# A change to a kernel

A Trainium2 kernel in raw Bass. Each change is traced through the code before it is run; then its result is given, and at the end why.

## The inputs

From the reference program:

~~~python
D_MODEL = 1024
BATCH = 1
SEQ = 512
DEPTH = 1
GRID_W = 64
CTX_LEN = 256
MIX_W = D_MODEL
NA_HEADS = 8
NA_HEAD_DIM = 64
NA_W = NA_HEADS * NA_HEAD_DIM
NA_KH = 8
NA_KW = 16
SGU_GROUPS = 8
SGU_W = MIX_W - NA_W
SGU_GROUP_DIM = SGU_W // SGU_GROUPS
SGU_CHUNK = 128
IN_COLS = 3 * NA_W + 2 * SGU_W
N_GROUPS = 4
EXPERTS_PER_GROUP = 4
N_EXPERTS = N_GROUPS * EXPERTS_PER_GROUP
TOP_K = 2
D_EXPERT = D_MODEL // 2
N_MOD = 6
EPS = 1e-6
DEPTH_2 = 2
D_MIX = D_MODEL
D_CONV = D_MIX // 4
D_LRU = D_MIX // 4
D_ATTN = D_MIX // 2
CONV_KERNEL = 31
LRU_HEADS = 4
LRU_HEAD_DIM = D_LRU // LRU_HEADS
LRU_CONV = 4
LRU_C = 8.0
HEAD_DIM = 64
N_Q_HEADS = D_ATTN // HEAD_DIM
N_KV_HEADS = 2
GQA_REP = N_Q_HEADS // N_KV_HEADS
KV_DIM = N_KV_HEADS * HEAD_DIM
WINDOW = 128
BLOCK = 128
REL_BUCKETS = 32
REL_MAX_DIST = 128
D_FF = 2816
ALPHA = (2.0 * DEPTH_2) ** 0.25
BETA = (8.0 * DEPTH_2) ** -0.25
LN_EPS = 1e-5
D_IN = 2 * D_CONV + 2 * D_LRU + D_ATTN + 2 * KV_DIM
def setup_inputs(seed=0):
    out = dict(first_inputs(seed))
    for name, value in second_inputs(seed + 1).items():
        if name != "x":
            out[name + "_2"] = value
    return out
def setup_inputs(seed=0):
    import zlib
    import numpy as np
    out = dict(_drawn_inputs(seed))
    spreads = {}
    factors = {'q_gain': 8.0,
     'k_gain': 8.0,
     'rpb': 8.0,
     'sgu_ln': 200.0,
     'sgu_b': 200.0,
     'out_gain': 16.587,
     'rg_b': 200.0,
     're_b': 200.0,
     'conv_dw_b_2': 8.0,
     'conv_ln_g_2': 3.138,
     'conv_ln_b_2': 8.0,
     'lru_conv_b_2': 3.857,
     'lru_ba_2': 64.0,
     'lru_bx_2': 31.638,
     'attn_sinks_2': 23.436,
     'rg_w': 2.889,
     're_w': 3.533,
     'w1': 2.746,
     'rel_bias_2': 2.782}
    for name, (base, spread) in spreads.items():
        noise = np.random.default_rng([zlib.crc32(name.encode()), seed]).standard_normal(out[name].shape)
        drawn = base * np.exp(spread * noise) if base else spread * noise
        out[name] = __import__('jax').numpy.asarray(drawn.astype(out[name].dtype))
    for name, factor in factors.items():
        out[name] = (out[name] * factor).astype(out[name].dtype)
    return out
~~~

## The kernel

This version passes the check below. Parts that the changes do not touch are left out, as marked.

~~~python
import concourse.bass as bass
from concourse import mybir
from contextlib import ExitStack
import numpy as np
import math
f32 = mybir.dt.float32
f32r = mybir.dt.float32r
ALU = mybir.AluOpType
ACT = mybir.ActivationFunctionType
AX = mybir.AxisListType
ds = bass.ds
P = 128
SEQ = 512
D = 1024
KC = D // P
TB = SEQ // P
HALF = 512
# ... lines 18 to 27 left out
N_LAYER = 2 * N_FFN + N_MIN + N_MOUT
# ... lines 29 to 32 left out
QH = 8
BAND = 2 * P
# ... lines 35 to 37 left out
DIST = 3 * P
CTX = 256
CB_ = CTX // P
EPS = 1e-6
NCOL = 5
NB_ROWS = 8
GRID = 64
# ... lines 45 to 47 left out
GROUPS, EPG, EXPERTS = 4, 4, 16
D_EXP = 512
MAX_BLOCKS = 23
N_WIN = 4 * 7
AW = 512
AN = D // AW
N_FIRST = N_WIN + 8
class Tile:
    def __init__(self, at, pairs=0):
        self.at, self.pairs, self.slot = at, pairs, at % 2
    def plus(self, n):
        return self.at + n + 2 * self.pairs
    def loads(self):
        return 16 * (self.at // 2 + 1) + 16 * self.pairs
class DistanceRows:
    def __init__(self, nc, sb, sem, A, PS):
        self.nc, self.A, self.PS = nc, A, PS
        self.rows = nc.dram_tensor("dist_rows", [QH, P, DIST], f32, kind="Internal").ap()
# ... lines 66 to 85 stand in the diff
    pass
def shared(nc, ctx):
    S = Shared()
    sb = lambda n, shape, dt=f32: ctx.enter_context(nc.sbuf_tensor(n, shape, dt))
    sem = lambda n: ctx.enter_context(nc.semaphore(n))
    S.xtok = sb("xtok", [P, TB, D])
    S.xT_hi = sb("xT_hi", [P, KC, SEQ], f32r)
    S.xT_lo = sb("xT_lo", [P, KC, SEQ], f32r)
    S.raw = sb("w_raw", [P, 2, D])
    S.whi = sb("w_part_hi", [P, 2, D], f32r)
    S.wlo = sb("w_part_lo", [P, 2, D], f32r)
    S.ident = sb("identity", [P, P])
    S.PS = ctx.enter_context(nc.psum_tensor("PS", [P, 8, 512], f32))
    S.w_loaded = [sem("w_loaded0"), sem("w_loaded1")]
    S.w_hi, S.w_lo, S.w_used = sem("w_hi_ready"), sem("w_lo_ready"), sem("w_used")
    return S
def first_block(nc, ctx0, S, A, stop=None):
    xtok, xT_hi, xT_lo, raw, whi, wlo, ident, PS = S.xtok, S.xT_hi, S.xT_lo, S.raw, S.whi, S.wlo, S.ident, S.PS
# ... lines 104 to 106 left out
    def sem(n):
        own_sems.append(nc.alloc_semaphore(n))
        return own_sems[-1]
    def sb(c, n, shape, dt=f32):
        return c.enter_context(nc.sbuf_tensor(n, shape, dt))
    def load_tile(sp, t, src):
        if t.plus(-1) > 0:
            sp.wait_ge(w_lo, t.plus(-1))
        sp.dma_start(raw[:, t.slot, :].rearrange("p (a n) -> p a n", n=src.shape[-1]), src).then_inc(w_loaded[t.slot], 16)
    def split_hi(t):
        nc.scalar.wait_ge(w_loaded[t.slot], t.loads())
        if t.plus(-1) > 0:
            nc.scalar.wait_ge(w_used, t.plus(-1))
        nc.scalar.activation(whi[:, t.slot, :], raw[:, t.slot, :], ACT.Copy).then_inc(w_hi, 1)
    def split_lo(t):
        nc.vector.wait_ge(w_hi, t.plus(1))
        nc.vector.tensor_tensor(wlo[:, t.slot, :], raw[:, t.slot, :], whi[:, t.slot, :].bitcast(f32), ALU.subtract).then_inc(w_lo, 1)
    def product(out, a, a_at, b, b_at, first, last):
        nc.tensor.matmul(out, a[0][a_at], b[0][b_at], start=first, stop=False)
        nc.tensor.matmul(out, a[0][a_at], b[1][b_at], start=False, stop=False)
        return nc.tensor.matmul(out, a[1][a_at], b[0][b_at], start=False, stop=last)
    W = (whi, wlo)
    XT = (xT_hi, xT_lo)
# ... lines 130 to 158 left out
    turns = [("f", 0, 0), ("f", 1, 1), ("r", 3, shf_new), ("r", 4, scf_new), ("r", 5, gf_new), ("r", 2, ga_row)]
    with nc.Block() as block:
# ... lines 161 to 175 left out
        def _(pool):
            nc.gpsimd.memset(rpad[:, :], 0.0)
            nc.gpsimd.memset(eps6[:, :], EPS)
            pool.drain().then_inc(s_rps, 1)
# ... lines 180 to 205 left out
        def _(dve):
            dve.wait_ge(s_cb, 1)
            nc.vector.tensor_copy(scb[:, :, :], sc2[:, :, 0:1].to_broadcast([P, KC, P])).then_inc(s_scb, 1)
            for n, (kind, sec, dst) in enumerate(turns):
                for h in range(AN):
# ... lines 211 to 222 left out
                    if 0 < i <= 2 * AN:
                        k = i - 1
                        dve.wait_ge(s_mtr, k + 1)
                        at = slice(k % AN * (AW // P), (k % AN + 1) * (AW // P))
# ... lines 227 to 280 left out
    HC = (hc_hi, hc_lo)
    def chunk(i):
        kc, of_ctx = i % KC, i // KC
        src = PS[:, 4 + kc // 2, kc % 2 * CTX:(kc % 2 + 1) * CTX] if of_ctx else PS[:, kc, :]
# ... lines 285 to 287 left out
        src, b, s, (hi, _), full = chunk(i)
# ... lines 289 to 293 left out
        nc.scalar.activation(hi, src, ACT.Identity, bias=b, scale=s).then_inc(hi1, 1)
    def modulate_dve(dve, i):
        src, b, s, (hi, lo), full = chunk(i)
# ... lines 297 to 308 left out
    with nc.Block() as block:
        @block.sync
        def _(sp):
            w_in_tile = lambda n: load_tile(sp, Tile(n), A["w_in"][0, n % 4 * 2 * P:(n % 4 + 1) * 2 * P, cols[n // 4] * HALF:(cols[n // 4] + 1) * HALF].rearrange("(k p) n -> p k n", p=P))
            w_in_tile(0)
            w_in_tile(1)
            sp.dma_start(xn[:, TB:, :], A["ctx"][0].rearrange("(b p) d -> p b d", p=P)).then_inc(s_ctx, 16)
            sp.dma_start(ln_row[:, :], A["sgu_ln"][0].partition_broadcast(P)).then_inc(s_row, 16)
            sp.dma_start(qk_gain[:, :], A["qk_gainT"]).then_inc(s_row, 16)
            for n in range(2, N_WIN):
                w_in_tile(n)
        @block.gpsimd
        def _(pool):
# ... lines 322 to 328 left out
            for up in range(2):
                at = slice(up * GRID, (up + 1) * GRID)
# ... lines 331 to 334 left out
        def _(pe):
# ... lines 336 to 342 left out
            for n in range(N_WIN):
# ... lines 344 to 359 left out
                src, nb = (XT, TB) if g < NCOL else (HC, CB_)
# ... lines 361 to 366 left out
        def _(act):
# ... lines 368 to 379 left out
            for g in range(7):
# ... lines 381 to 396 left out
                d, fn = dst[g]
# ... lines 398 to 478 left out
    with nc.Block() as block:
        @block.sync
        def _(sp):
            sp.dma_start(wsT[:, :, :], A["sgu_wT"]).then_inc(s_w, 16)
            sp.dma_start(bsT[:, :], A["sgu_bT"]).then_inc(s_w, 16)
# ... lines 484 to 503 left out
        def _(act):
            for c in range(4):
                act.wait_ge(tq, 2 * c + 1)
                nc.scalar.activation(qT[:, c, :], PS[:, c, :], ACT.Copy, scale=qk_gain[:, 0:1]).then_inc(ev3, 1)
                act.wait_ge(tq, 2 * c + 2)
                nc.scalar.activation(kT[:, c, 0:SEQ], PS[:, 4 + c, :], ACT.Copy).then_inc(ev3, 1)
            for c in range(4):
                act.wait_ge(tq, 8 + c + 1)
                nc.scalar.activation(kT[:, c, SEQ:], PS[:, c, 0:CTX], ACT.Copy).then_inc(ev3, 1)
# ... lines 513 to 516 left out
            nc.scalar.activation(ssum[:, 0:TB], ssum[:, 0:TB], ACT.Sqrt, bias=eps6[:, 0:1], scale=1.0 / HALF).then_inc(sgr, 1)
        @block.vector
        def _(dve):
            for h in range(8):
                dve.wait_ge(sg, h // 2 * 2 + 2)
                u = ug[:, :, h * HD:(h + 1) * HD]
                nc.vector.scalar_tensor_tensor(u, PS[:, 4 + h // 2, (h % 2) * 256:(h % 2 + 1) * 256].rearrange("p (b d) -> p b d", d=HD), bsT[:, h:h + 1], u, ALU.add, ALU.mult).then_inc(so, 1)
            dve.wait_ge(sgr, 1)
            nc.vector.reciprocal(ssum[:, 0:TB], ssum[:, 0:TB])
            dve.drain()
            for b in range(TB):
                nc.vector.tensor_scalar(ug[:, b, :], ug[:, b, :], ssum[:, b:b + 1], None, ALU.mult)
    att = ExitStack()
# ... lines 530 to 532 left out
    flat_hi, flat_lo = (t[:, :, :].rearrange("p k n -> p (k n)") for t in (xT_hi, xT_lo))
# ... lines 534 to 539 left out
    pT = spare[:, 2 * NK:4 * NK].rearrange("p (s j q) -> p s j q", s=2, q=P)
    mx = sb(att, "row_max1", [P, 2, 2])
    nmx = sb(att, "neg_max1", [P, 2])
    dn = sb(att, "row_sum1", [P, 2, 2])
    rdn = sb(att, "row_inv1", [P, 4])
# ... lines 545 to 551 stand in the diff
        @block.gpsimd
        def _(pool):
# ... lines 554 to 567 stand in the diff
                    ch, p, b, s = unit(w)
                    if w % (2 * TB) == 0:
                        pe.wait_ge(a_st, HPI * c + ch + 1)
                    if w >= 2:
                        pe.wait_ge(a_pr, n + w - 1)
                    h, at = 2 * ch + p, slice(b * P, (b + 1) * P)
# ... lines 574 to 602 left out
        def _(act):
            with act.Fori(0, 4 // HPI) as c:
# ... lines 605 to 617 left out
                for w in range(UNITS):
# ... lines 619 to 622 left out
                    act.wait_ge(a_tr, n + w + 1)
                    if w >= 2:
                        act.wait_ge(a_o, n + w - 1)
                    nc.scalar.activation(pT[:, w % 2, 0:4, :].rearrange("p j q -> p (j q)"), PS[:, 4, :], ACT.Copy).then_inc(a_pt, 1)
# ... lines 627 to 632 stand in the diff
                    for p in range(2):
                        V.tensor_copy(k_hi[own[1 - p], 2 * ch + p, :].unsqueeze(1), kT[own[p], ds(HPI * c + ch, 1), :])
                    dve.wait_ge(a_q, HPI * c + ch + 1)
                    for p in range(2):
                        h, cc = 2 * ch + p, ds(HPI * c + ch, 1)
# ... lines 638 to 659 left out
                def finish(w):
                    ch, p, b, s = unit(w)
                    dve.wait_ge(a_o, n + w + 1)
                    V.tensor_scalar(ona[:, b, ds((2 * (HPI * c + ch) + p) * HD, HD)], PS[:, 6 + s, 0:HD], rdn[:, w % 4:w % 4 + 1], None, ALU.mult).then_inc(a_oo, 1)
# ... lines 664 to 678 left out
    with nc.Block() as block:
        @block.sync
        def _(sp):
            for n in range(8):
                half, kp = n // 4, n % 4
                load_tile(sp, Tile(N_WIN + n), A["w_out"][0, kp * 2 * P:(kp + 1) * 2 * P, half * HALF:(half + 1) * HALF].rearrange("(k p) n -> p k n", p=P))
# ... lines 685 to 731 left out
        def _(pe):
            for i in range(KC):
                kc = (i + 4) % KC
                src = ug if kc >= 4 else ona
# ... lines 736 to 757 left out
    moe = ExitStack()
    hf = sb(moe, "h_ffn", [P, TB, D])
    slots = sb(moe, "slots", [P, 2, TB])
    slot_i = sb(moe, "slot_index", [P, 2, TB], mybir.dt.int32)
# ... lines 762 to 767 stand in the diff
    hfT = sb(rt, "hfT", [P, KC, SEQ])
    rw = sb(rt, "router_w", [P, KC, 20])
    rb = sb(rt, "router_b", [P, 20])
    lower = sb(rt, "before", [P, P])
    ones = sb(rt, "ones_rt", [P, P])
    first4 = sb(rt, "first4", [P, 4])
    jrow = sb(rt, "block_numbers", [P, 24])
    lg = sb(rt, "logits", [P, TB, 20])
# ... lines 776 to 782 stand in the diff
    with nc.Block() as block:
        @block.sync
        def _(sp):
            for k, row in enumerate((shf_row, scf_row)):
                sp.dma_start(row[:, :], late_rows[k, :].partition_broadcast(P)).then_inc(late_loaded, 16)
            for d, n in ((rw[:, :, :], "router_w"), (lower[:, :], "before"), (first4[:, :], "first4"), (jrow[:, :], "jrow")):
                sp.dma_start(d, A[n]).then_inc(q_ld, 16)
# ... lines 790 to 795 stand in the diff
            nc.gpsimd.memset(r16[:, 5, 0, :], 1.0)
            pool.drain().then_inc(q_x, 1)
        @block.scalar
        def _(act):
            for b in range(TB):
                nc.scalar.activation(hfT[:, 2 * b:2 * b + 2, :].rearrange("p a n -> p (a n)"), xtok[:, b, :], ACT.Square, accum_out=ssum[:, b:b + 1])
            act.drain()
            nc.scalar.activation(ssum[:, 0:TB], ssum[:, 0:TB], ACT.Sqrt, bias=eps6[:, 0:1], scale=1.0 / D).then_inc(q_ss, 1)
            for kc in range(0, KC, 2):
                act.wait_ge(q_tr, kc + 1)
                nc.scalar.activation(hfT[:, kc, :], PS[:, kc, :], ACT.Copy).then_inc(q_ev, 1)
            act.wait_ge(q_e1, 1)
            nc.scalar.activation(r4[:, 1, :, :], r4[:, 0, :, :], ACT.Exp).then_inc(q_e2, 1)
            act.wait_ge(q_e1, 2)
            nc.scalar.activation(r1[:, 6, :], r1[:, 5, :], ACT.Exp).then_inc(q_e2, 1)
# ... lines 811 to 834 left out
        def _(dve):
            V = nc.vector
            TT, TS = V.tensor_tensor, V.tensor_scalar
            dr = dve.drain
# ... lines 839 to 845 left out
            for b in range(TB):
                TT(hf[:, b, :], hf[:, b, :], shf_row[:, :], ALU.add).then_inc(q_n, 1)
            for kc in range(1, KC, 2):
                dve.wait_ge(q_tr, kc + 1)
# ... lines 850 to 855 stand in the diff
            b4 = lambda a: a.unsqueeze(2).to_broadcast([P, TB, 4])
            def first_max(src, top, hot, t):
                V.tensor_reduce(top, src, AX.X, ALU.max)
                dr()
# ... lines 860 to 869 left out
            dr().then_inc(q_e1, 1)
# ... lines 871 to 884 left out
            dr().then_inc(q_e1, 1)
# ... lines 886 to 890 left out
            dr().then_inc(q_m, 1)
# ... lines 892 to 896 left out
            dr()
            V.reciprocal(gates[:, 0, :], r1[:, 8, :])
            dr()
            TT(gates[:, 1, :], gates[:, 0, :], r1[:, 6, :], ALU.mult)
# ... lines 901 to 919 stand in the diff
                dr()
# ... lines 921 to 942 stand in the diff
    sl = sb(ex, "silu_e", [P, D_EXP])
    hid = sb(ex, "hidden_e", [P, D_EXP])
# ... lines 945 to 1003 stand in the diff
                pe.wait_ge(e_xs, 16 * n)
# ... lines 1005 to 1110 stand in the diff
            pool.wait_ge(e_all, 1)
# ... lines 1112 to 1127 stand in the diff
                dve.drain()
                V.scalar_tensor_tensor(xtok[:, b, :], yB[:, b, :], gates[:, 1, b:b + 1], xtok[:, b, :], ALU.mult, ALU.add)
    fn.close()
    moe.close()
    ctx.close()
    nc.clear_and_free_semaphores(own_sems)
    nc.all_engine_barrier()
def second_block(nc, ctx, T0, S, A):
    xtok, xT_hi, xT_lo, raw, whi, wlo, ident, PS = S.xtok, S.xT_hi, S.xT_lo, S.raw, S.whi, S.wlo, S.ident, S.PS
    w_loaded, w_hi, w_lo, w_used = S.w_loaded, S.w_hi, S.w_lo, S.w_used
    def sem(n):
        return ctx.enter_context(nc.semaphore(n))
    def sb(c, n, shape, dt=f32):
        return c.enter_context(nc.sbuf_tensor(n, shape, dt))
    def load_tile(sp, t, src):
        sp.wait_ge(w_lo, t.plus(-1))
        sp.dma_start(raw[:, t.slot, :].rearrange("p (a n) -> p a n", n=src.shape[-1]), src).then_inc(w_loaded[t.slot], 16)
    def split_hi(t):
        nc.scalar.wait_ge(w_loaded[t.slot], t.loads())
        nc.scalar.wait_ge(w_used, t.plus(-1))
        nc.scalar.activation(whi[:, t.slot, :], raw[:, t.slot, :], ACT.Copy).then_inc(w_hi, 1)
    def split_lo(t):
        nc.vector.wait_ge(w_hi, t.plus(1))
        nc.vector.tensor_tensor(wlo[:, t.slot, :], raw[:, t.slot, :], whi[:, t.slot, :].bitcast(f32), ALU.subtract).then_inc(w_lo, 1)
    def product(out, a, a_at, b, b_at, first, last):
        nc.tensor.matmul(out, a[0][a_at], b[0][b_at], start=first, stop=False)
        nc.tensor.matmul(out, a[0][a_at], b[1][b_at], start=False, stop=False)
        return nc.tensor.matmul(out, a[1][a_at], b[0][b_at], start=False, stop=last)
    W = (whi, wlo)
    XT = (xT_hi, xT_lo)
# ... lines 1158 to 1166 left out
    def half_sums(bank, h):
        def of(b):
            at = xtok[:, b, h * HALF:(h + 1) * HALF]
# ... lines 1170 to 1227 left out
        def _(pool):
            nc.gpsimd.memset(eps[:, :], LN_EPS)
# ... lines 1230 to 1238 left out
    class Ahead:
        def __init__(self, tiles, src):
            self.tiles, self.src = tiles, src
# ... lines 1242 to 1244 left out
        def hi(self, i):
            if self.tiles:
                split_hi(self.tiles[i])
        def lo(self, i):
            if self.tiles:
                split_lo(self.tiles[i])
    def ffn(j, l, T, T_next):
# ... lines 1252 to 1254 left out
        with ExitStack() as c:
            h_hi = sb(c, f"h_hi{j}", [P, FC, SEQ], f32r)
            h_lo = sb(c, f"h_lo{j}", [P, FC, SEQ], f32r)
            silu = sb(c, f"silu{j}", [P, 2, SEQ])
            hsum = sb(c, f"hsum{j}", [P, 2, SEQ])
            H = (h_hi, h_lo)
            with nc.Block() as block:
# ... lines 1262 to 1316 left out
                def _(dve):
# ... lines 1318 to 1321 left out
                    for kc in range(KC):
                        dve.wait_ge(f["hi_ready"], v * KC + kc + 1)
                        src = PS[:, kc, :] if j == 0 else tmp[:, kc % 2, :]
# ... lines 1325 to 1359 left out
                def _(pool):
                    if j == 1:
                        residual_affine(pool, 3 * l + 2, f["tr_done"], KC * (v + 1))
                        pool.wait_ge(rows_loaded, 96 * (l + 1))
                        pool.wait_ge(odd_normalised, 2 * l + 1)
                        affine(nc.gpsimd, 1)
# ... lines 1366 to 1408 left out
        def _(pool):
            nc.gpsimd.memset(ones_ch[:, :], 1.0 / 256.0)
    def mixer(l, T, T_next):
# ... lines 1412 to 1415 left out
        with ExitStack() as c:
# ... lines 1417 to 1620 left out
            with nc.Block() as block:
                @block.sync
                def _(sp):
                    ahead_out.load(sp)
                @block.gpsimd
                def _(pool):
                    pool.wait_ge(m["tanh_out"], l + 1)
                    nc.gpsimd.tensor_tensor(xc[:, :, :], xc[:, :, :], i_g[:, :, :], ALU.mult)
                    pool.drain()
                    nc.gpsimd.tensor_scalar(i_g[:, :, :], th[:, :, :], 1.0, None, ALU.add).then_inc(m["divisor"], 1)
                @block.tensor
                def _(pe):
                    def scores(u):
                        p, at = u % 2, 2 * (u % 2)
# ... lines 1635 to 1789 left out
                def _(sp):
                    for n in range(2, N_MOUT):
                        load_tile(sp, T(N_MIN + n), mout_src(l, n))
                    ahead.load(sp)
# ... lines 1794 to 1872 left out
    at = np.arange(3 * P)
# ... lines 1874 to 1877 left out
    back = 2 * P - 1 - at
# ... lines 1879 to 1894 left out
    A = {n: g(n) for n in (
        "x", "ctx", "w_ada", "b_ada", "w_in", "rpb", "sgu_ln", "w_out", "rg_b", "re_b", "w1", "w3", "w2", "ffn_w_gate_2", "ffn_w_up_2",
        "ffn_w_down_2", "ln_g_2", "ln_b_2", "lru_wa_2", "lru_wx_2", "w_out_2")}
# ... lines 1898 to 1910 left out
    rows = [g("conv_dw_w_2")] + [g(n)[:, None] for n in ("conv_dw_b_2", "conv_ln_g_2", "conv_ln_b_2")] + [g("lru_conv_w_2")] + [
        g(n)[:, None] for n in ("lru_conv_b_2", "lru_ba_2", "lru_bx_2", "lru_lambda_2")]
# ... lines 1913 to 1917 left out
        S = shared(nc, ctx)
# ... lines 1919 to 1923 left out
            def _(sp):
                sp.dma_start(out[0].rearrange("(b p) d -> p b d", p=P), S.xtok[:, :, :]).then_inc(stored, 16)
                sp.wait_ge(stored, 16)
# ... lines 1927 to 1930 left out
    arrays, A = {}, {}
    for name, a in laid_out(inputs).items():
        arrays["in_" + name] = a
        A[name] = nc.dram_tensor("in_" + name, a.shape, mybir.dt.from_np(a.dtype), kind="ExternalInput").ap()
# ... lines 1935 to 1937 left out
~~~

## The check

Each version is built for the chip and then run in the instruction-level simulator with its race detector on. The run must end, and the outputs must be finite and agree with the reference within bounds. A version can fail by a data race, a semaphore race, a deadlock, NaN or inf, wrong values, a read of memory that it has not written, or a refusal by the build. The simulator fills memory that was never written with NaN and refuses most reads of bytes that still belong to an earlier tile. The race detector takes semaphore waits and drains, with what follows from them, as order. Queue order serves between TensorE's matmuls and transposes, except in the row-tile case below; on another engine it does not order a compute instruction's write after an earlier compute instruction's read, whatever the distance. It also counts as data races, when nothing orders them, two engines on one PSUM bank and 32-partition quadrant, reads included; two matmuls from different row tiles of one tiling mode into one bank and quadrant; and two Pool instructions in which different Q7 cores both read or both write the same 16 partitions, the cores being counted from each operand's start partition. A wait on an engine's compute instruction covers its earlier compute instructions. Most reads of SBUF or PSUM bytes last written under another tensor's name are refused, padding included.

## Change 1, to the kernel above

~~~diff
--- before.py
+++ after.py
@@ -66,20 +66,21 @@
         self.bucket_hot, self.relb = sb("bucket_hot", [32, DIST]), sb("relb", [32, QH])
         self.mask, self.by_dist = sb("distance_mask", [QH, DIST]), sb("by_dist", [QH, DIST])
         self.loaded, self.product, self.ready, self.stored = [sem("dist_" + n) for n in ("loaded", "product", "ready", "stored")]
-    def sync(self, sp):
+    def loads(self, sp):
         sp.dma_start(self.bucket_hot[:, :], self.A["bucket_hot"]).then_inc(self.loaded, 16)
         sp.dma_start(self.relb[:, :], self.A["rel_bias_2"]).then_inc(self.loaded, 16)
         sp.dma_start(self.mask[:, :], self.A["distance_mask"]).then_inc(self.loaded, 16)
+    def stores(self, sp):
         sp.wait_ge(self.ready, 1)
         for h in range(QH):
             sp.dma_start(self.rows[h:h + 1, :, :], self.by_dist[h:h + 1, :].unsqueeze(1).to_broadcast([1, P, DIST])).then_inc(self.stored, 16)
         sp.wait_ge(self.stored, 16 * QH)
     def tensor(self, pe):
         pe.wait_ge(self.loaded, 48)
-        self.nc.tensor.matmul(self.PS[0:QH, 0, 0:DIST], self.relb[:, :], self.bucket_hot[:, :], start=True, stop=True).then_inc(self.product, 1)
+        self.nc.tensor.matmul(self.PS[0:QH, 7, 0:DIST], self.relb[:, :], self.bucket_hot[:, :], start=True, stop=True).then_inc(self.product, 1)
     def vector(self, dve):
         dve.wait_ge(self.product, 1)
-        self.nc.vector.tensor_tensor(self.by_dist[:, :], self.PS[0:QH, 0, 0:DIST], self.mask[:, :], ALU.add).then_inc(self.ready, 1)
+        self.nc.vector.tensor_tensor(self.by_dist[:, :], self.PS[0:QH, 7, 0:DIST], self.mask[:, :], ALU.add).then_inc(self.ready, 1)
     def table(self):
         return bass.AP(self.rows.tensor, P - 1, [[DIST - 1, P], [P * DIST, QH], [1, BAND]])
 class Shared:
@@ -545,7 +546,8 @@
     ona = q_tok
     a_q, a_st, a_sc, a_mx, a_pr, a_tr, a_pt, a_ptv, a_o, a_oo = [sem("na_" + n) for n in ("hi_parts", "staged", "scores", "max", "probs", "ptr", "pt", "pt_v", "o", "out")]
     s_z, s_zd = sem("zeros_set"), sem("rows_cleared")
-    MIN_BLOCKS = 2 * SEQ // P
+    MIN_BLOCKS = EXPERTS
+    S.distance_rows = DistanceRows(nc, lambda n, shape: sb(att, n, shape), sem, A, PS)
     def unit(w):
         return w // (2 * TB), w // TB % 2, w % TB, w % 2
     with nc.Block() as block:
@@ -554,14 +556,17 @@
             nc.gpsimd.memset(vs[:, 0:2, :], 0.0).then_inc(s_z, 1)
         @block.sync
         def _(sp):
+            S.distance_rows.loads(sp)
             sp.wait_ge(s_z, 1)
             sp.dma_start(ys[MIN_BLOCKS * P:, :].rearrange("(j p) d -> p j d", p=P),
                          vs[:, 0:2, :].rearrange("p a n -> p (a n)").unsqueeze(1).to_broadcast([P, MAX_BLOCKS - MIN_BLOCKS, D])).then_inc(s_zd, 16)
             sp.dma_start(xs_rows.rearrange("(j p) d -> p j d", p=P),
                          vs[:, 0:2, :].rearrange("p a n -> p (a n)").unsqueeze(1).to_broadcast([P, MAX_BLOCKS + 1, D])).then_inc(s_zd, 16)
+            S.distance_rows.stores(sp)
             sp.wait_ge(s_zd, 32)
         @block.tensor
         def _(pe):
+            S.distance_rows.tensor(pe)
             with pe.Fori(0, 4 // HPI) as c:
                 n = c * UNITS
                 def scores(w):
@@ -627,6 +632,7 @@
         @block.vector
         def _(dve):
             V = nc.vector
+            S.distance_rows.vector(dve)
             with dve.Fori(0, 4 // HPI) as c:
                 n = c * UNITS
                 def lo_parts(ch):
@@ -762,6 +768,18 @@
     gates = sb(moe, "gates", [P, 2, TB])
     gf_row = sb(moe, "gf_row", [P, D])
     plan = sb(moe, "plan", [P, 32], mybir.dt.int32)
+    RAW, PART, FIRST, NT = 12, 6, 8, 12
+    raw_more = sb(moe, "expert_w_raw", [P, RAW - 2, D])
+    e_ld = [sem(f"ex_loaded{k}") for k in range(RAW)]
+    def e_raw(s):
+        s %= RAW
+        return raw_more[:, s, :] if s < RAW - 2 else raw[:, s - RAW + 2, :]
+    def load_up(sp, s, e, n):
+        src = A["w1" if n < 4 else "w3"][0, e, n % 4 * 2 * P:(n % 4 + 1) * 2 * P, :].rearrange("a (k p) n -> p (a k) n", p=P)
+        sp.dma_start(e_raw(s).rearrange("p (a n) -> p a n", n=D_EXP), src).then_inc(e_ld[s % RAW], 16)
+    def load_down(sp, s, e, k):
+        src = A["w2"][0, e, k * P:(k + 1) * P, :].rearrange("a (k p) n -> p (a k) n", p=P)
+        sp.dma_start(e_raw(s).rearrange("p (a n) -> p a n", n=D), src).then_inc(e_ld[s % RAW], 16)
     rt = ExitStack()
     shf_row, scf_row = sb(rt, "shf_row", [P, D]), sb(rt, "scf_row", [P, D])
     late_loaded, gf_loaded = sem("late_rows_loaded"), sem("gf_row_loaded")
@@ -776,7 +794,8 @@
     r4 = sb(rt, "r4", [P, 8, TB, 4])
     r1 = sb(rt, "r1", [P, 12, TB])
     r16 = sb(rt, "r16", [P, 6, TB, 16])
-    cnt = sb(rt, "counts", [P, 8, 16])
+    cnt = sb(rt, "counts", [P, 9, 16])
+    jmore = sb(rt, "block_constants", [P, 2, 24])
     bj = sb(rt, "by_block", [P, 24, 16])
     bjf = sb(rt, "by_block_sum", [P, 32])
     q_ld, q_ss, q_n, q_tr, q_ev, q_lg, q_e1, q_e2, q_m, q_rk, q_x, q_ev_v = [sem("rt_" + n) for n in ("loaded", "root", "norm", "tr", "evac", "logits", "exp1", "exp2", "mask", "rank", "in", "evac_v")]
@@ -790,6 +809,10 @@
             sp.dma_start(rb[:, 0:4], A["rg_b"][0].partition_broadcast(P)).then_inc(q_ld, 16)
             sp.dma_start(gf_row[:, :], late_rows[2, :].partition_broadcast(P)).then_inc(gf_loaded, 16)
             sp.dma_start(rb[:, 4:20], A["re_b"][0].rearrange("g e -> (g e)").partition_broadcast(P)).then_inc(q_ld, 16)
+            for n in range(FIRST):
+                load_up(sp, n, slice(0, 1), n)
+            for n in range(RAW - FIRST):
+                load_up(sp, FIRST + n, slice(1, 2), n)
         @block.gpsimd
         def _(pool):
             nc.gpsimd.memset(ones[:, :], 1.0)
@@ -850,6 +873,9 @@
                 V.tensor_copy(hfT[:, kc, :], PS[:, kc, :]).then_inc(q_ev_v, 1)
             dve.wait_ge(q_x, 1)
             dve.wait_ge(q_ld, 96)
+            TS(cnt[:, 8, :], jrow[:, 0:16], float(P), None, ALU.mult)
+            TS(jmore[:, 0, :], jrow[:, :], -float(EXPERTS), None, ALU.add)
+            V.scalar_tensor_tensor(jmore[:, 1, :], jrow[:, :], float(EXPERTS), jrow[:, :], ALU.is_lt, ALU.mult)
             dve.wait_ge(q_lg, 1)
             TT(lg[:, :, :], PS[:, 0:TB, 0:20], rb[:, :].unsqueeze(1).to_broadcast([P, TB, 20]), ALU.add)
             dr()
@@ -901,19 +927,25 @@
             dve.wait_ge(q_rk, 1)
             V.tensor_copy(cnt[:, 0, :], PS[:, 0, 0:16])
             dr()
-            for k in range(4):
+            for k in range(1, 4):
                 TS(cnt[:, 1 + k, :], cnt[:, 0, :], float(P * k), None, ALU.is_gt)
-            dr()
-            for k in range(1, 4):
-                TT(cnt[:, 1, :], cnt[:, 1, :], cnt[:, 1 + k, :], ALU.add)
-                dr()
+            TS(r16[:, 4, :, :], PS[:, 4:8, 0:16], float(P), None, ALU.is_ge)
+            TT(r16[:, 3, :, :], PS[:, 4:8, 0:16], cnt[:, 8, :].unsqueeze(1).to_broadcast([P, TB, 16]), ALU.add)
+            TT(cnt[:, 1, :], cnt[:, 2, :], cnt[:, 3, :], ALU.add)
+            dr()
+            TT(cnt[:, 1, :], cnt[:, 1, :], cnt[:, 4, :], ALU.add)
+            dr()
             V.tensor_tensor_scan(cnt[:, 5, :], r16[:, 5, 0, :], cnt[:, 1, :], 0.0, ALU.mult, ALU.add)
             dr()
             TT(cnt[:, 6, :], cnt[:, 5, :], cnt[:, 1, :], ALU.subtract)
             dr()
-            TS(cnt[:, 6, :], cnt[:, 6, :], float(P), None, ALU.mult)
-            dr()
-            TT(r16[:, 3, :, :], PS[:, 4:8, 0:16], cnt[:, 6, :].unsqueeze(1).to_broadcast([P, TB, 16]), ALU.add)
+            TT(cnt[:, 6, :], cnt[:, 6, :], jrow[:, 0:16], ALU.subtract)
+            dr()
+            TS(cnt[:, 7, :], cnt[:, 6, :], float(EXPERTS - 1), float(P), ALU.add, ALU.mult)
+            dr()
+            TT(r16[:, 4, :, :], r16[:, 4, :, :], cnt[:, 7, :].unsqueeze(1).to_broadcast([P, TB, 16]), ALU.mult)
+            dr()
+            TT(r16[:, 3, :, :], r16[:, 3, :, :], r16[:, 4, :, :], ALU.add)
             dr()
             for k in range(2):
                 TT(r16[:, 4, :, :], r16[:, 3, :, :], r16[:, k, :, :], ALU.mult)
@@ -921,22 +953,26 @@
                 V.tensor_reduce(slots[:, k, :], r16[:, 4, :, :], AX.X, ALU.add)
                 dr()
             V.tensor_copy(slot_i[:, :, :], slots[:, :, :])
-            TT(bj[:, :, :], cnt[:, 5, :].unsqueeze(1).to_broadcast([P, 24, 16]), jrow[:, :].unsqueeze(2).to_broadcast([P, 24, 16]), ALU.is_le)
+            TT(bj[:, :, :], cnt[:, 5, :].unsqueeze(1).to_broadcast([P, 24, 16]), jmore[:, 0, :].unsqueeze(2).to_broadcast([P, 24, 16]), ALU.is_le)
             dr()
             V.tensor_reduce(bjf[:, 0:24], bj[:, :, :], AX.X, ALU.add)
             dr()
+            V.scalar_tensor_tensor(bjf[:, 0:24], bjf[:, 0:24], float(EXPERTS - 1), jmore[:, 1, :], ALU.min, ALU.add)
+            TS(bjf[:, 24:25], cnt[:, 5, 15:16], float(EXPERTS), None, ALU.add)
+            dr()
             TS(bjf[:, 0:24], bjf[:, 0:24], float(EXPERTS - 1), None, ALU.min)
-            V.tensor_copy(bjf[:, 24:25], cnt[:, 5, 15:16])
             dr()
             V.tensor_copy(plan[:, 0:25], bjf[:, 0:25])
             dve.wait_ge(gf_loaded, 16)
     rt.close()
     ex = ExitStack()
-    ER, NT = 6, 12
     KE = D_EXP // P
-    e_raw = sb(ex, "expert_w_raw", [P, ER, D])
-    e_whi = sb(ex, "expert_w_hi", [P, ER, D], f32r)
-    e_wlo = sb(ex, "expert_w_lo", [P, ER, D], f32r)
+    flat_hi, flat_lo = (t[:, :, :].rearrange("p k n -> p (k n)").rearrange("p (s n) -> p s n", n=D) for t in (xT_hi, xT_lo))
+    def part(flat, more, s):
+        s %= PART
+        return flat[:, s, :] if s < 4 else more[:, s - 4, :]
+    e_whi = lambda s: part(flat_hi, whi, s)
+    e_wlo = lambda s: part(flat_lo, wlo, s)
     xs_tok = sb(ex, "slot_tokens", [P, D])
     xs_hi = sb(ex, "rows_T_hi", [P, KC, P], f32r)
     xs_lo = sb(ex, "rows_T_lo", [P, KC, P], f32r)
@@ -945,59 +981,79 @@
     hT_hi = sb(ex, "hidden_T_hi", [P, KE, P], f32r)
     hT_lo = sb(ex, "hidden_T_lo", [P, KE, P], f32r)
     yb = sb(ex, "y_buf", [P, D])
-    EW, XS, HT = (e_whi, e_wlo), (xs_hi, xs_lo), (hT_hi, hT_lo)
-    e_ld = [sem(f"ex_loaded{k}") for k in range(ER)]
-    e_hi, e_ld_v, e_ld_p, e_used, e_sc, e_xs, e_xt, e_xh, e_xl, e_sl, e_hd, e_tr, e_hh, e_hl, e_y, e_st, e_all = [
+    XS, HT = (xs_hi, xs_lo), (hT_hi, hT_lo)
+    e_hi, e_lo_v, e_lo_p, e_used, e_sc, e_xs, e_xt, e_xh, e_xl, e_sl, e_hd, e_tr, e_hh, e_hl, e_y, e_st, e_all = [
         sem("ex_" + n) for n in ("hi", "lo_vector", "lo_gpsimd", "used", "rows_scattered", "rows_loaded", "rows_tr", "rows_hi", "rows_lo", "silu", "hid", "tr",
                                  "hT_hi", "hT_lo", "y", "store", "all_stored")]
-    V_TILES = [n for n in range(NT) if n % 3 != 2]
-    P_TILES = [n for n in range(NT) if n % 3 == 2]
-    def wait_lo(engine, j, n):
-        if n in V_TILES:
-            engine.wait_ge(e_ld_v, len(V_TILES) * j + V_TILES.index(n) + 1)
-        else:
-            engine.wait_ge(e_ld_p, len(P_TILES) * j + P_TILES.index(n) + 1)
-    def expert_lo(wait, op, j, n, done):
-        wait(e_hi, NT * j + n + 1)
-        op(e_wlo[:, n % ER, :], e_raw[:, n % ER, :], e_whi[:, n % ER, :].bitcast(f32), ALU.subtract).then_inc(done, 1)
+    V_FIRST, P_FIRST = [0, 1, 3, 4, 6, 7], [2, 5]
+    V_TILES, P_TILES = [0, 1, 3, 4, 6, 7, 9, 10], [2, 5, 8, 11]
+    class At:
+        def __init__(self, j, n, back=0):
+            self.first = isinstance(j, int) and j == back
+            self.n = n
+            self.slot = n if self.first else FIRST + n
+            turns = 0 if self.first else j - (1 + back)
+            v, p = (V_FIRST, P_FIRST) if self.first else (V_TILES, P_TILES)
+            self.on_vector = n in v
+            done = n + 1 if self.first else FIRST + n + 1
+            lows = v.index(n) + 1 if self.on_vector else p.index(n) + 1
+            if not self.first:
+                lows += len(V_FIRST) if self.on_vector else len(P_FIRST)
+            self.done = turns * NT + done
+            self.free = turns * NT + (done - PART)
+            self.loads = turns * 16 + 16 * (self.slot // RAW + 1)
+            self.lows = turns * len(V_TILES if self.on_vector else P_TILES) + lows
+    def wait_lo(engine, t):
+        engine.wait_ge(e_lo_v if t.on_vector else e_lo_p, t.lows)
+    def expert_lo(wait, op, t, done):
+        wait(e_hi, t.done)
+        op(e_wlo(t.slot), e_raw(t.slot), e_whi(t.slot).bitcast(f32), ALU.subtract).then_inc(done, 1)
     with nc.Block() as block:
         @block.sync
         def _(sp):
             def rows(j):
                 sp.dma_start(xs_tok[:, :], xs_rows[ds(j * P, P), :]).then_inc(e_xs, 16)
-            def turn(j, first):
-                e = sp.value_load(plan[0:1, j:j + 1] if first else plan[0:1, ds(j, 1)], min_val=0, max_val=EXPERTS - 1)
-                for n in range(NT):
-                    if first and n == ER:
-                        sp.wait_ge(e_sc, 16 * 2 * TB)
-                        rows(0)
-                        sp.wait_ge(e_xt, 1)
-                        rows(1)
-                    if not first and n == 0:
-                        sp.wait_ge(e_xt, j + 1)
-                        rows(j + 1)
-                    if n >= ER:
-                        wait_lo(sp, j, n - ER)
-                    elif not first:
-                        wait_lo(sp, j - 1, n + ER)
-                    if n < 8:
-                        src = A["w1" if n < 4 else "w3"][0, ds(e, 1), n % 4 * 2 * P:(n % 4 + 1) * 2 * P, :].rearrange("a (k p) n -> p (a k) n", p=P)
-                    else:
-                        src = A["w2"][0, ds(e, 1), (n - 8) * P:(n - 7) * P, :].rearrange("a (k p) n -> p (a k) n", p=P)
-                    sp.dma_start(e_raw[:, n % ER, :].rearrange("p (a n) -> p a n", n=src.shape[-1]), src).then_inc(e_ld[n % ER], 16)
-            n_blocks = sp.value_load(plan[0:1, 24:25], min_val=8, max_val=MAX_BLOCKS)
-            turn(0, True)
-            with sp.Fori(1, n_blocks) as j:
-                turn(j, False)
+            n_blocks = sp.value_load(plan[0:1, 24:25], min_val=EXPERTS, max_val=MAX_BLOCKS)
+            sp.wait_ge(e_sc, 16 * 2 * TB)
+            rows(0)
+            for n in range(RAW - FIRST, FIRST):
+                wait_lo(sp, At(0, n - RAW + FIRST))
+                load_up(sp, FIRST + n, slice(1, 2), n)
+            sp.wait_ge(e_xt, 1)
+            rows(1)
+            for k in range(4):
+                wait_lo(sp, At(0, k + 4))
+                load_down(sp, FIRST + 8 + k, slice(0, 1), k)
+            with sp.Fori(2, n_blocks) as j:
+                e = sp.value_load(plan[0:1, ds(j, 1)], min_val=0, max_val=EXPERTS - 1)
+                for n in range(8):
+                    wait_lo(sp, At(j, n, 1))
+                    load_up(sp, FIRST + n, ds(e, 1), n)
+                    if n == 3:
+                        sp.wait_ge(e_xt, j)
+                        rows(j)
+                e = sp.value_load(plan[0:1, ds(j - 1, 1)], min_val=0, max_val=EXPERTS - 1)
+                for k in range(4):
+                    wait_lo(sp, At(j, 8 + k, 1))
+                    load_down(sp, FIRST + 8 + k, ds(e, 1), k)
+            sp.wait_ge(e_xt, n_blocks)
+            rows(n_blocks)
+            e = sp.value_load(plan[0:1, ds(n_blocks - 1, 1)], min_val=0, max_val=EXPERTS - 1)
+            for k in range(4):
+                wait_lo(sp, At(n_blocks, k, 1))
+                load_down(sp, FIRST + k, ds(e, 1), k)
         @block.gpsimd
         def _(pool):
             for k in range(2):
                 for b in range(TB):
                     nc.gpsimd.indirect_dma_start(out=xs_rows[:, :], out_offset=bass.IndirectOffsetOnAxis(ap=slot_i[:, k, b:b + 1], axis=0), in_=hf[:, b, :], in_offset=None).then_inc(e_sc, 16)
-            n_blocks = pool.value_load(plan[0:1, 24:25], min_val=8, max_val=MAX_BLOCKS)
-            with pool.Fori(0, n_blocks) as j:
+            n_blocks = pool.value_load(plan[0:1, 24:25], min_val=EXPERTS, max_val=MAX_BLOCKS)
+            for n in P_FIRST:
+                expert_lo(pool.wait_ge, nc.gpsimd.tensor_tensor, At(0, n), e_lo_p)
+            with pool.Fori(1, n_blocks) as j:
                 for n in P_TILES:
-                    expert_lo(pool.wait_ge, nc.gpsimd.tensor_tensor, j, n, e_ld_p)
+                    expert_lo(pool.wait_ge, nc.gpsimd.tensor_tensor, At(j, n), e_lo_p)
+            expert_lo(pool.wait_ge, nc.gpsimd.tensor_tensor, At(n_blocks, 2), e_lo_p)
         @block.tensor
         def _(pe):
             def rows_T(n):
@@ -1005,106 +1061,162 @@
                 for kc in range(KC):
                     last = nc.tensor.transpose(PS[:, kc // 4, (kc % 4) * P:(kc % 4 + 1) * P], xs_tok[:, kc * P:(kc + 1) * P], ident[:, :])
                 last.then_inc(e_xt, 1)
-            def turn(j, first):
-                pe.wait_ge(e_xh, j + 1)
+            def up(t):
+                n = t.n
+                wait_lo(pe, t)
+                for kk in range(2):
+                    kc = n % 4 * 2 + kk
+                    last = product(PS[:, 2 + n // 4, :], XS, (slice(None), kc), (e_whi(t.slot), e_wlo(t.slot)), (slice(None), slice(kk * D_EXP, (kk + 1) * D_EXP)), kc == 0, kc == KC - 1)
+                last.then_inc(e_used, 1)
+            def down(t, k):
+                wait_lo(pe, t)
+                for h in range(2):
+                    last = product(PS[:, 6 + h, :], HT, (slice(None), k), (e_whi(t.slot), e_wlo(t.slot)), (slice(None), slice(h * HALF, (h + 1) * HALF)), k == 0, k == KE - 1)
+                last.then_inc(e_used, 1)
+            def hidden_T(n):
+                for k in range(KE):
+                    last = nc.tensor.transpose(PS[:, 4, k * P:(k + 1) * P], hid[:, k * P:(k + 1) * P], ident[:, :])
+                last.then_inc(e_tr, 1)
+            n_blocks = pe.value_load(plan[0:1, 24:25], min_val=EXPERTS, max_val=MAX_BLOCKS)
+            rows_T(1)
+            pe.wait_ge(e_xl, 1)
+            for n in range(FIRST):
+                up(At(0, n))
+                if n == 5:
+                    rows_T(2)
+            with pe.Fori(1, n_blocks) as j:
+                pe.wait_ge(e_hd, j + 1)
                 pe.wait_ge(e_xl, j + 1)
                 for n in range(8):
-                    wait_lo(pe, j, n)
-                    for kk in range(2):
-                        kc = n % 4 * 2 + kk
-                        last = product(PS[:, 2 + n // 4, :], XS, (slice(None), kc), EW, (slice(None), n % ER, slice(kk * D_EXP, (kk + 1) * D_EXP)), kc == 0, kc == KC - 1)
-                    last.then_inc(e_used, 1)
-                rows_T(j + 2)
-                pe.wait_ge(e_hd, j + 1)
+                    up(At(j, n))
+                    if n == 0:
+                        hidden_T(j)
+                    if n == 5:
+                        rows_T(j + 2)
+                pe.wait_ge(e_hl, j)
+                pe.wait_ge(e_y, j)
                 for k in range(KE):
-                    last = nc.tensor.transpose(PS[:, 2, k * P:(k + 1) * P], hid[:, k * P:(k + 1) * P], ident[:, :])
-                last.then_inc(e_tr, 1)
-                pe.wait_ge(e_hh, j + 1)
-                pe.wait_ge(e_hl, j + 1)
-                if not first:
-                    pe.wait_ge(e_y, j)
-                for k in range(KE):
-                    wait_lo(pe, j, 8 + k)
-                    for h in range(2):
-                        last = product(PS[:, 6 + h, :], HT, (slice(None), k), EW, (slice(None), (8 + k) % ER, slice(h * HALF, (h + 1) * HALF)), k == 0, k == KE - 1)
-                    last.then_inc(e_used, 1)
-            n_blocks = pe.value_load(plan[0:1, 24:25], min_val=8, max_val=MAX_BLOCKS)
-            rows_T(1)
-            turn(0, True)
-            with pe.Fori(1, n_blocks) as j:
-                turn(j, False)
+                    down(At(j, 8 + k), k)
+            pe.wait_ge(e_hd, n_blocks + 1)
+            hidden_T(n_blocks)
+            pe.wait_ge(e_hl, n_blocks)
+            pe.wait_ge(e_y, n_blocks)
+            for k in range(KE):
+                down(At(n_blocks, k), k)
         @block.scalar
         def _(act):
             def store(n):
-                act.wait_ge(e_y, n)
+                act.wait_ge(e_y, n + 1)
                 act.dma_start(ys[ds(n * P - P, P), :], yb[:, :]).then_inc(e_st, 16)
-            def hi(j, n, first):
-                act.wait_ge(e_ld[n % ER], 32 * j + 16 * (n // ER) + 16)
-                if n >= ER or not first:
-                    act.wait_ge(e_used, NT * j + n - ER + 1)
-                nc.scalar.activation(e_whi[:, n % ER, :], e_raw[:, n % ER, :], ACT.Copy).then_inc(e_hi, 1)
+            def hi(t):
+                act.wait_ge(e_ld[t.slot % RAW], t.loads)
+                if not (t.first and t.n < PART):
+                    act.wait_ge(e_used, t.free)
+                nc.scalar.activation(e_whi(t.slot), e_raw(t.slot), ACT.Copy).then_inc(e_hi, 1)
             def rows_hi(n):
                 act.wait_ge(e_xt, n)
                 nc.scalar.activation(xs_hi[:, :, :].rearrange("p k n -> p (k n)"), PS[:, 0:2, :].rearrange("p a n -> p (a n)"), ACT.Copy).then_inc(e_xh, 1)
+            def hidden_hi(n):
+                act.wait_ge(e_tr, n)
+                nc.scalar.activation(hT_hi[:, :, :].rearrange("p k n -> p (k n)"), PS[:, 4, :], ACT.Copy).then_inc(e_hh, 1)
+            def silu(n, t):
+                act.wait_ge(e_used, t.done)
+                act.wait_ge(e_hd, n)
+                nc.scalar.activation(sl[:, :], PS[:, 2, :], ACT.Silu).then_inc(e_sl, 1)
+            n_blocks = act.value_load(plan[0:1, 24:25], min_val=EXPERTS, max_val=MAX_BLOCKS)
+            for n in range(PART):
+                hi(At(0, n))
+            rows_hi(1)
+            for n in range(PART, FIRST):
+                hi(At(0, n))
             def turn(j, first):
-                for n in range(ER):
-                    hi(j, n, first)
+                hi(At(j, 0))
+                hi(At(j, 1))
+                if first:
+                    silu(1, At(0, 3))
+                    for n in range(2, 5):
+                        hi(At(j, n))
+                act.wait_ge(e_used, At(j, 7, 1).done)
+                rows_hi(j + 1)
+                for n in range(5 if first else 2, 7):
+                    hi(At(j, n))
+                hidden_hi(j)
                 if not first:
-                    store(j)
-                for n in range(ER, ER + 3):
-                    hi(j, n, first)
-                act.wait_ge(e_used, NT * j + 4)
-                nc.scalar.activation(sl[:, :], PS[:, 2, :], ACT.Silu).then_inc(e_sl, 1)
-                for n in range(ER + 3, NT):
-                    hi(j, n, first)
-                rows_hi(j + 2)
-                act.wait_ge(e_tr, j + 1)
-                nc.scalar.activation(hT_hi[:, :, :].rearrange("p k n -> p (k n)"), PS[:, 2, :], ACT.Copy).then_inc(e_hh, 1)
-            n_blocks = act.value_load(plan[0:1, 24:25], min_val=8, max_val=MAX_BLOCKS)
-            rows_hi(1)
-            turn(0, True)
-            with act.Fori(1, n_blocks) as j:
+                    store(j - 1)
+                for n in range(7, 10):
+                    hi(At(j, n))
+                silu(j + 1, At(j, 3))
+                hi(At(j, 10))
+                hi(At(j, 11))
+            turn(1, True)
+            with act.Fori(2, n_blocks) as j:
                 turn(j, False)
+            for k in range(4):
+                hi(At(n_blocks, k))
+            hidden_hi(n_blocks)
+            store(n_blocks - 1)
             store(n_blocks)
             act.wait_ge(e_st, 16 * n_blocks + 16)
             act.sem_inc(e_all, 1)
         @block.vector
         def _(dve):
             V = nc.vector
+            def lo(t):
+                expert_lo(dve.wait_ge, V.tensor_tensor, t, e_lo_v)
             def rows_lo(n):
                 dve.wait_ge(e_xh, n)
                 V.tensor_tensor(xs_lo[:, :, :].rearrange("p k n -> p (k n)"), PS[:, 0:2, :].rearrange("p a n -> p (a n)"), xs_hi[:, :, :].rearrange("p k n -> p (k n)").bitcast(f32), ALU.subtract).then_inc(e_xl, 1)
-            def gated(n):
-                dve.wait_ge(e_used, NT * n)
+            def gated(n, done):
+                dve.wait_ge(e_used, done)
                 dve.wait_ge(e_st, 16 * n)
                 V.tensor_tensor(yb[:, :], PS[:, 6:8, :].rearrange("p a n -> p (a n)"), gf_row[:, :], ALU.mult).then_inc(e_y, 1)
+            def hidden(n, t):
+                dve.wait_ge(e_sl, n)
+                dve.wait_ge(e_used, t.done)
+                V.tensor_tensor(hid[:, :], sl[:, :], PS[:, 3, :], ALU.mult).then_inc(e_hd, 1)
+            def hidden_lo(n):
+                dve.wait_ge(e_hh, n)
+                V.tensor_tensor(hT_lo[:, :, :].rearrange("p k n -> p (k n)"), PS[:, 4, :], hT_hi[:, :, :].rearrange("p k n -> p (k n)").bitcast(f32), ALU.subtract).then_inc(e_hl, 1)
+            V.sem_inc(e_st, 16)
+            V.sem_inc(e_y, 1)
+            V.sem_inc(e_hd, 1)
+            n_blocks = dve.value_load(plan[0:1, 24:25], min_val=EXPERTS, max_val=MAX_BLOCKS)
+            for n in V_FIRST[:4]:
+                lo(At(0, n))
+            rows_lo(1)
+            for n in V_FIRST[4:]:
+                lo(At(0, n))
             def turn(j, first):
-                for n in V_TILES[:4]:
-                    expert_lo(dve.wait_ge, V.tensor_tensor, j, n, e_ld_v)
+                lo(At(j, 0))
+                lo(At(j, 1))
+                if first:
+                    lo(At(j, 3))
+                    lo(At(j, 4))
+                hidden(j, At(j, 7, 1))
+                rows_lo(j + 1)
                 if not first:
-                    gated(j)
-                for n in V_TILES[4:7]:
-                    expert_lo(dve.wait_ge, V.tensor_tensor, j, n, e_ld_v)
-                dve.wait_ge(e_sl, j + 1)
-                dve.wait_ge(e_used, NT * j + 8)
-                V.tensor_tensor(hid[:, :], sl[:, :], PS[:, 3, :], ALU.mult).then_inc(e_hd, 1)
-                expert_lo(dve.wait_ge, V.tensor_tensor, j, V_TILES[7], e_ld_v)
-                dve.wait_ge(e_hh, j + 1)
-                V.tensor_tensor(hT_lo[:, :, :].rearrange("p k n -> p (k n)"), PS[:, 2, :], hT_hi[:, :, :].rearrange("p k n -> p (k n)").bitcast(f32), ALU.subtract).then_inc(e_hl, 1)
-                rows_lo(j + 2)
-            V.sem_inc(e_st, 16)
-            n_blocks = dve.value_load(plan[0:1, 24:25], min_val=8, max_val=MAX_BLOCKS)
-            rows_lo(1)
-            turn(0, True)
-            with dve.Fori(1, n_blocks) as j:
+                    lo(At(j, 3))
+                    lo(At(j, 4))
+                    gated(j - 1, At(j, 11, 1).done)
+                lo(At(j, 6))
+                hidden_lo(j)
+                for n in (7, 9, 10):
+                    lo(At(j, n))
+            turn(1, True)
+            with dve.Fori(2, n_blocks) as j:
                 turn(j, False)
-            gated(n_blocks)
+            lo(At(n_blocks, 0))
+            lo(At(n_blocks, 1))
+            hidden(n_blocks, At(n_blocks, 7, 1))
+            lo(At(n_blocks, 3))
+            gated(n_blocks - 1, At(n_blocks, 11, 1).done)
+            hidden_lo(n_blocks)
+            gated(n_blocks, At(n_blocks, 3).done)
     ex.close()
     fn = ExitStack()
     yA = sb(fn, "y_first", [P, TB, D])
     yB = sb(fn, "y_second", [P, TB, D])
     s_ga = [sem(f"y_rows{b}") for b in range(TB)]
-    S.distance_rows = DistanceRows(nc, lambda n, shape: sb(fn, n, shape), sem, A, PS)
     with nc.Block() as block:
         @block.gpsimd
         def _(pool):
@@ -1112,16 +1224,9 @@
             for b in range(TB):
                 for k, d in ((0, yA), (1, yB)):
                     nc.gpsimd.indirect_dma_start(out=d[:, b, :], out_offset=None, in_=ys[:, :], in_offset=bass.IndirectOffsetOnAxis(ap=slot_i[:, k, b:b + 1], axis=0)).then_inc(s_ga[b], 16)
-        @block.sync
-        def _(sp):
-            S.distance_rows.sync(sp)
-        @block.tensor
-        def _(pe):
-            S.distance_rows.tensor(pe)
         @block.vector
         def _(dve):
             V = nc.vector
-            S.distance_rows.vector(dve)
             for b in range(TB):
                 dve.wait_ge(s_ga[b], 32)
                 V.scalar_tensor_tensor(xtok[:, b, :], yA[:, b, :], gates[:, 0, b:b + 1], xtok[:, b, :], ALU.mult, ALU.add)
~~~

### Trace

1. The diff in order.
 - `DistanceRows`: `sync` becomes `loads` and `stores`; its matmul and its Vector read move from PSUM bank 0 to bank 7.
 - Attention block: `MIN_BLOCKS` goes from 8 to 16; the distance tensors are allocated in `att`; its loads, stores, matmul and add join this block.
 - `moe`: `raw_more` has 10 slots, with `raw` giving two more; there are 12 `e_ld` semaphores, `load_up` and `load_down`.
 - Router tensors: `cnt` has 9 rows; `jmore` is new.
 - Router sync: 12 weight tiles are loaded early.
 - Router vector: constants go into `cnt[:, 8]` and `jmore`; block counts, slot numbers and the expert of each block use new arithmetic; drains are moved.
 - Expert block: `e_whi` and `e_wlo` take 4 slots of `xT_*` and 2 of `whi`/`wlo`; class `At` counts; all five engines run a skewed pipeline.
 - Last block: the distance work is removed.

2. Bank 7 in attention. `PS[0:QH, 7, 0:DIST]` is written by PE and read by Vector before both loops. Output units use `PS[:, 6 + s, 0:HD]`, so unit w=1 writes bank 7. Does that write follow the Vector read? In `scores`, PE waits `a_st` first and `a_pr` from w=2; for w=1 the output needs transposed probabilities that come from Vector work issued after `vector(dve)`. A wait on a later Vector instruction covers the add. Earlier users of bank 7 lie behind the block's end. The setters of some of these semaphores are left out, but `self.ready` and the printed order show no conflict.

3. Distance stores. `loads` gives `loaded` 48, and the matmul waits for 48. The mask is covered for Vector through `product`. `stores` waits `ready` 1 and ends on 128 = 16*8. This order closes. The tensors add 3*1536+32 = 4640 bytes in `att`; the total cannot be formed from the printed lines.

4. `MIN_BLOCKS = 16`. Each expert now owns block e, and overflow follows. Counts total 1024 and one expert has at most 512. An extra block needs a count of 129 or more, so at most 7 extras exist (7*129 = 903). 16+7 = 23 = `MAX_BLOCKS`. Rows from 16*128 up are cleared in `ys`; `xs_rows` is cleared over 24 blocks. Bounds hold.

5. Slot arithmetic. For rank r below 128: r + 128e. For r = 130, e = 3, with `before` = 1 extra block: `cnt[:, 6]` = 1-3 = -2, `cnt[:, 7]` = (-2+15)*128 = 1664, and the sum is 130+384+1664 = 2178 = 17*128+2. Block 16+1, row 2 is right. Block 17 maps to the number of experts with scan value <= 17-16 = 1, which skips the owner of block 16. The min/add on `jmore[:, 1]` leaves j for j<16: `jmore[:, 0]` is negative there and counts 0. For j>=16 it adds 0. The values are as intended once operands are ready.

6. Drains in that same chain. The writes are
 `for k in range(1, 4): TS(cnt[:, 1 + k, :], cnt[:, 0, :], float(P * k), None, ALU.is_gt)`,
 which by hand write `cnt[:, 2]` (k=1), `cnt[:, 3]` (k=2) and `cnt[:, 4]` (k=3). Then come `TS(r16[:, 4, ...])` and `TT(r16[:, 3, ...])`, and then `TT(cnt[:, 1, :], cnt[:, 2, :], cnt[:, 3, :], ALU.add)`. The first `dr()` after the loop is below that TT. Is anything between the write of `cnt[:, 3]` and its read? Only `TS` of `cnt[:, 4]` and the two `r16` instructions, all on Vector. There is no wait, no `dr()` and no increment. The old text had `dr()` right after the loop, and it is removed.

7. Does distance on the queue order the pair? The Trainium skill's VectorE page says the automatic pipeline DRAIN does not make a same-engine read after write safe, and that a semaphore or one intervening operation removed the stale reads measured. So the chip may well give right numbers here, since three operations separate write and read. The check's detector, however, takes waits and drains as order, and queue order only between TensorE instructions. `cnt[:, 2]` and `cnt[:, 3]` are written and read with neither. The pair stays unordered on every schedule.

8. Neighbouring instructions. `r16[:, 4]` and `r16[:, 3]` are written after a `dr()`, and are multiplied after several. `cnt[:, 8]` is written before the `dr()` following the logits. `cnt[:, 4]` is read after the new `dr()`. The two `bjf` writes touch 0:24 and 24:25, and the `min` follows a `dr()`. Only the pair of step 6 is open.

9. Early loads. Tiles 0 to 9 go to `raw_more`, 10 and 11 to `raw[:, 0:2]`. `raw` was last read by the output-projection splits, in an earlier block. `xT_hi` and `xT_lo` as part buffers are written before being read in the expert block, under their own names. This closes.

10. Counters. `At(0, n)`: done n+1. `At(1, 0)`: slot 8, done 9, free 3, loads 16. `At(1, 4)`: slot 12, loads 32, reusing `e_ld[0]` after `At(0, 0)` was split; SP waits exactly that. Down tiles of block 0 sit at slots 16 to 19, after `At(0, 4..7)`. Middle, j=5: `At(5, 3)` has turns 4, done 48+12 = 60, free 54, loads 64+16 = 80; SP waits `At(5, 3, 1)`, turns 3, the same slot's previous use. Last: `At(n_blocks, k)` uses slot 8+k, and SP waits the turn before. The counts agree.

11. Progress in turn 1. PE waits `e_hd` 2; Vector began it with 1 and does `hidden(1)` after tiles 0, 1, 3 and 4. Tile 4 needs free 13-6 = 7, met by the first eight ups. `silu(1)` waits `e_used` 4. Then `hidden_T(1)` follows `up(At(1, 0))`, and Activation reaches `hidden_hi(1)` after tile 6, free 9, which that same up gives. `rows_hi(2)` waits for 8 used, after `rows_T(2)` issued at n=5. No cycle appears.

12. Banks in the expert block. Bank 2 is rewritten only after `e_hd` j+1, which follows the silu read; bank 3 likewise. Bank 4 is rewritten by `hidden_T(j)` after the earlier `e_hl` wait. Banks 6 and 7 wait `e_y` j, with the initial increment standing for turn 0. These are ordered.

13. Weighing. The arithmetic and the new pipeline hold as far as printed. The one open place is the sum of `cnt[:, 2]` and `cnt[:, 3]`, read on Vector with no drain or wait after their writes. It is in the router block, before the expert block runs, and does not depend on the schedule. The forecast is a reported data race on `counts`; the doubt left is whether three instructions between would satisfy the detector for a read after a write.

Verdict before the run: it fails with a data race (chance of passing: 17 in 100).

### Result

The version failed with a data race.

~~~text
RaceCondition: Single-core race (core 0)
READ(counts) without proper synchronization with prior op WRITE(counts) which is DVE instruction #498, but this READ is only synchronized with DVE instructions through #497.
Prior Instruction I-3616 : DVE TensorScalarPtr out=[dt.float32@counts_set+32:[[144, 128], [1, 16]]] in=[dt.float32@counts_set:[[144, 128], [1, 16]], 128] op0=AluOpType.is_gt reverse0=False op1=AluOpType.bypass reverse1=False apply_transpose=False is_tensor_scalar_addr=False is_scalar_tensor_tensor=False is_tensor_tensor_scan=False negate_second_output=False 
Current Instruction I-3621 : DVE TensorTensor out=[dt.float32@counts_set+16:[[144, 128], [1, 16]]] in=[dt.float32@counts_set+32:[[144, 128], [1, 16]], dt.float32@counts_set+48:[[144, 128], [1, 16]]] op=AluOpType.add 
~~~

## Why change 1 failed

Another version passed the same check. Against the failing version (the hunks that bear on the fault; 12 others are left out):

~~~diff
--- before.py
+++ after.py
@@ -931,6 +931,7 @@
                 TS(cnt[:, 1 + k, :], cnt[:, 0, :], float(P * k), None, ALU.is_gt)
             TS(r16[:, 4, :, :], PS[:, 4:8, 0:16], float(P), None, ALU.is_ge)
             TT(r16[:, 3, :, :], PS[:, 4:8, 0:16], cnt[:, 8, :].unsqueeze(1).to_broadcast([P, TB, 16]), ALU.add)
+            dr()
             TT(cnt[:, 1, :], cnt[:, 2, :], cnt[:, 3, :], ALU.add)
             dr()
             TT(cnt[:, 1, :], cnt[:, 1, :], cnt[:, 4, :], ALU.add)
~~~

The message names the pair: the write at `counts_set+32`, which is `cnt[:, 2, :]` with `is_gt` against 128, and the read in `TT(cnt[:, 1, :], cnt[:, 2, :], cnt[:, 3, :], ALU.add)`. The change removed the `dr()` that stood directly after the `is_gt` loop. It moved the first sum ahead of the next `dr()`, so the writes of `cnt[:, 2]`, `cnt[:, 3]` and `cnt[:, 4]`, then the two `r16` instructions, then the read follow each other on Vector with no drain or wait. The last `dr()` stands before the loop, which fits "only synchronized with DVE instructions through #497" against write #498. In the passing kernel the `dr()` after the loop protected this read.

The repair puts `dr()` immediately before the sum. That is a real ordering and cures the fault. The other 12 hunks are not printed; the heading of the diff says that they do not bear on the fault.

The deciding rule is the check's statement that waits and drains count as order, with queue order serving only TensorE; the message applies it. On a chip the outcome is unclear: the Trainium skill's VectorE page denies that the automatic DRAIN makes such a read safe, yet reports that one intervening Vector instruction removed the measured staleness. Here four instructions separate the named write from the read, and three separate the `cnt[:, 3]` write.

The trace in hindsight. Steps 6 and 7 decided it, naming the exact buffers, the removed `dr()` and the read. Step 3's 4640 bytes is right: `bucket_hot`, `mask` and `by_dist` take 3*1536 = 4608 bytes and `relb` takes 32. Step 4 reaches the right bound by an incomplete argument: a second or third extra block of one expert costs only 128 more rows, so 7*129 = 903 does not rule out eight. Eight extras need at least 385 + 385 + 257 = 1027 rows, more than the 1024 there are, so seven is the most. The counts in steps 10 and 11 agree with the printed code. Steps 2 and 9 rested partly on left-out lines. The result settles the doubt in step 13: the reported pair has four Vector instructions between write and read, and they do not satisfy the detector. The `cnt[:, 3]` pair, with three between, is not reported separately. Whether the expert pipeline of steps 10 to 12 passes unaltered is not run, since the passing version also changes its tail.

To carry over. When a change removes or moves a Vector drain while regrouping small operations, list every write since the last remaining drain and check that no instruction reads one of them before the next drain or a wait that covers the write.
